# A change to a kernel

A Trainium2 kernel in raw Bass. Each change is traced through the code before it is run; then its result is given, and at the end why.

## The inputs

From the reference program:

~~~python
D_MODEL = 1024
BATCH = 1
SEQ = 256
DEPTH = 1
CHUNK = 64
N_META = 16
SB_BLOCK = 128
HEAD_DIM = 64
SB_HEADS = D_MODEL // 128
RW_HEADS = D_MODEL // 128
C_SB = SB_HEADS * HEAD_DIM
C_RW = RW_HEADS * HEAD_DIM
W_LORA = 64
A_LORA = 64
V_LORA = 32
G_LORA = 160
RW_COLS = 3 * C_RW + W_LORA + A_LORA + G_LORA
IN_COLS = 3 * C_SB + RW_COLS + 2 * D_MODEL
FFN_HIDDEN = ((8 * D_MODEL // 3 + 255) // 256) * 256
RMS_EPS = 1e-6
GN_EPS = 64e-5
DEPTH_2 = 2
N_MIX_HEADS = D_MODEL // HEAD_DIM
A_Q_HEADS = N_MIX_HEADS // 2
A_KV_HEADS = 2
B_Q_HEADS = N_MIX_HEADS - A_Q_HEADS
B_KV_HEADS = 2
MIX_WIDTH = (A_Q_HEADS + B_Q_HEADS) * HEAD_DIM
QA_W = A_Q_HEADS * HEAD_DIM
KVA_W = A_KV_HEADS * HEAD_DIM
QB_W = B_Q_HEADS * HEAD_DIM
KVB_W = B_KV_HEADS * HEAD_DIM
IN_WIDTH = QA_W + 2 * KVA_W + QB_W + 2 * KVB_W
SPLITS = [QA_W, QA_W + KVA_W, QA_W + 2 * KVA_W, QA_W + 2 * KVA_W + QB_W,
          QA_W + 2 * KVA_W + QB_W + KVB_W]
BLOCK = 128
WINDOW = 128
GRID_W = 64
def setup_inputs(seed=0):
    out = dict(first_inputs(seed))
    for name, value in second_inputs(seed + 1).items():
        if name != "x":
            out[name + "_2"] = value
    return out
def setup_inputs(seed=0):
    import zlib
    import numpy as np
    out = dict(_drawn_inputs(seed))
    spreads = {}
    factors = {'w_up': 3.917,
     'a0': 4.467,
     'k_k': 3.899,
     'k_a': 2.988,
     'ln_x_w': 3.396,
     'ln_x_b': 3.059,
     'qn_g_2': 8.0,
     'kn_g_2': 8.0,
     'sink_2': 8.0,
     'gn_a_g_2': 6.753,
     'gn_b_g_2': 7.287,
     'peer_u_2': 2.932}
    for name, (base, spread) in spreads.items():
        noise = np.random.default_rng([zlib.crc32(name.encode()), seed]).standard_normal(out[name].shape)
        drawn = base * np.exp(spread * noise) if base else spread * noise
        out[name] = __import__('jax').numpy.asarray(drawn.astype(out[name].dtype))
    for name, factor in factors.items():
        out[name] = (out[name] * factor).astype(out[name].dtype)
    return out
~~~

## The kernel

This version passes the check below. Parts that the changes do not touch are left out, as marked.

~~~python
from contextlib import ExitStack
import numpy as np
import concourse.bass as bass
from concourse import mybir
F32 = mybir.dt.float32
U32 = mybir.dt.uint32
F32R = mybir.dt.float32r
BF = mybir.dt.bfloat16
HF = mybir.dt.float16
GATE = 2.0 ** 15
ALU = mybir.AluOpType
ACT = mybir.ActivationFunctionType
# ... lines 13 to 85 left out
    def up(self, key, *steps, by=1):
        if self.make and key not in self.sem:
            self.sem[key] = self.make(key)
        self.n[key] = self.n.get(key, 0) + by
        for x in steps:
            assert self.make or x not in self.at, x
            assert not self.make or self.at[x] == (key, self.n[key]), x
            self.at[x] = (key, self.n[key])
        return self.sem.get(key), by
    def to(self, *step):
        assert not self.make or step in self.at, step
        return self.at.get(step, ("", 0))
# ... lines 98 to 102 left out
    def wait_ge(self, key, n):
        if self.s.make and n > self.past.get(key, 0):
            self.past[key] = n
            if key not in self.s.sem:
                self.s.sem[key] = self.s.make(key)
            self.e.wait_ge(self.s.sem[key], n)
# ... lines 109 to 111 left out
def stream(d):
    out = []
    both, pool, dve = ("dve", "pool"), ("pool", "pool"), ("dve", "dve")
    def add(name, src, cut=True, dims=None, low=both):
# ... lines 116 to 133 left out
    for l in range(2):
        for i in range(3):
            for g in range(4):
                src = d["w_in_2"][l, g * 256:(g + 1) * 256, i * 512:(i + 1) * 512]
                add(("win", l, i, g), src.rearrange("(k p) n -> p k n", p=128), dims=2,
                    low=both if (i, g) < (0, 2) else pool)
# ... lines 140 to 164 left out
        self.i, self.name, self.src, self.cut = i, name, src, cut
# ... lines 166 to 170 left out
        self.low = low
# ... lines 172 to 184 left out
class Memory:
    def __init__(self, T, PB, d, out, kept):
        self.T, self.PB, self.d, self.kept = T, PB, d, kept
# ... lines 188 to 192 left out
        for i, (name, src, cut, dims, low) in enumerate(stream(d)):
            self.units.append(Unit(self, i, name, src, cut, dims, low, g))
            g += 2 if cut else 0
        ar = self.ar
        self.Hv = H[:, :].rearrange("p (t n) -> p t n", t=2)
# ... lines 198 to 202 left out
        self.HT = [T[n][:, 0:2048].rearrange("p (c t) -> p c t", c=8) for n in ("HTh", "HTl")]
        self.scr = ar(0, 1024)
        self.xs = ar(1024, 3072).rearrange("p (i n) -> p i n", i=3)
        self.tok = ((self.meta, 16), (self.Hv[:, 0, :], 128), (self.Hv[:, 1, :], 128))
# ... lines 207 to 235 left out
        self.XN = ar(0, 2048).rearrange("p (t n) -> p t n", t=2)
        self.SG = [ar(2048 + i * 256, 256) for i in range(2)]
        self.AC = [[T[n][:, i * 256:(i + 1) * 256] for n in ("WH", "WL")] for i in range(2)]
        self.TY = [ar(30000 + i * 256, 256) for i in range(2)]
# ... lines 240 to 311 left out
    def K(self, n, i):
        o, w = PACK[n]
        return self.pk[:, o + i:o + i + 1]
# ... lines 315 to 318 left out
        return self.WM[i][0:n, k * 8 * n:(k + 1) * 8 * n].rearrange("p (h t) -> p h t", h=8)
    def mask(self, nm, n, hs, off=0):
        return self.C(nm)[0:n, off:off + n].unsqueeze(1).to_broadcast([n, hs, n])
    def parity(self, mv, par):
        return mv.rearrange("p (f two) t -> p f two t", two=2)[:, :, par, :]
    def heads(self, psum, n):
        return psum[0:n, 0:4 * n].rearrange("p (f t) -> p f t", f=4)
ALL = slice(None)
T1 = 4 * NT
M, A, S = ALU.mult, ALU.add, ALU.subtract
# ... lines 329 to 334 stand in the diff
RB = {1: (0, 1), 2: (6, 7)}
RK = {1: (2, 3), 2: (0, 1)}
YB = {1: (2, 3), 2: (6, 7)}
Y0B = {0: (2, 3), 1: (4, 5), 2: (4, 1)}
GATE_BANK = (0, 1, 2, 0, 1, 7, 7, 7, 6, 7, 0, 1, 2, 3, 0, 1)
RAW_GATES = 5
Z_BANK = (0, 1, 2, 3, 0, 1, 2, 3)
SIDE = 4
DECAY = float(np.exp(np.float32(-0.5)))
VB = [(4, 0, 128), (5, 128, 128), (6, 256, 16)]
# ... lines 345 to 347 left out
def tensor(e, s, m):
    w, units, PB = Waits(e, s), Units(m), m.PB
    free = {b: [] for b in range(8)}
    turn = [0]
    def bank():
        turn[0] = (turn[0] + 1) % 4
        return turn[0]
    def emptied(b):
        for step in free[b]:
            w.wait_ge(*s.to(*step))
# ... lines 358 to 363 left out
    def tp(o, i):
        n = i.shape[0]
        return e.transpose(o, i, m.C("ident")[0:n, 0:n])
    def warm(b, n):
        emptied(b)
        for _ in range(n):
            mm(PB[b][:, 0:256], m.one[:, 0:128], m.one, True, True)
    def product(u, o, moving, ready, *steps):
        for c in range(8):
            g = u.g[c // 4]
            w.wait_ge(*s.to("lo", g))
            w.wait_ge(*s.to(*ready(c)))
# ... lines 376 to 380 left out
    def projected(u, rows, lo, step, b=None):
        b = bank() if b is None else b
        emptied(b)
        product(u, PB[b][0:rows, 0:NT - lo], lambda c: m.pair(m.XT, ALL, c, slice(lo, NT)), lambda c: ("xt", c), step)
        return b
    w.wait_ge(*s.to("ident"))
    warm(7, 40)
    for c in range(8):
        b = c % 4
        emptied(b)
        w.wait_ge(*s.to("xs"))
        for i, (o, n) in enumerate(BLK):
            x = tp(PB[b][:, o:o + n], m.xs[0:n, i, c * 128:(c + 1) * 128])
        x.then_inc(*s.up("xt_ps", ("xt_ps", c)))
        free[b] = [("xt", c)]
    def rw_tile(n):
        i, rows = RWS[n]
        b = projected(units.take("rw", i), rows, 0, ("rw_ps", n))
        free[b] = [("shift_in", n)]
    def lora(f):
        cs = slice(f * 128, (f + 1) * 128)
        for k, (name, r) in enumerate((("sw", PAR[0]), ("aa", PAR[1]))):
            b = SIDE + (2 * f + k) % 4
            emptied(b)
# ... lines 405 to 407 left out
            free[b] = [(name, f)]
    def head_sums(name, src, ready, done):
        for f in range(4):
            b = SIDE + f
            emptied(b)
            w.wait_ge(*s.to("const"))
            w.wait_ge(*s.to(ready))
            mm(PB[b][:, 0:NT], m.C("bones"), src[:, f, :], True, True).then_inc(*s.up("heads_ps", (name, f)))
            free[b] = [(done, f)]
    def row_tile(a, i, b):
        o, n = BLK[i]
        emptied(b)
        for f in range(4):
            x = tp(PB[b][0:n, f * 128:(f + 1) * 128], (m.BT, m.KT, m.VR)[a][:, f, o:o + n])
        x.then_inc(*s.up("nn_ps", ("nn_ps", a, i)))
        free[b] = [("nn", a, i)]
    for n in range(15):
# ... lines 425 to 427 left out
        elif n == 10:
            head_sums("kk_ps", m.RN, "kk2", "kkn")
    for f in range(4):
        b = projected(units.take("q", f), 128, 16, ("q_ps", f))
        free[b] = [("q", f)]
    for f in range(4):
        b, cs = SIDE + f, slice(f * 128, (f + 1) * 128)
        emptied(b)
# ... lines 436 to 439 left out
        free[b] = [("gt", f)]
    for f in range(4):
        b = projected(units.take("k", f), 128, 0, ("k_ps", f))
        free[b] = [("k", f)]
        if f == 1:
            head_sums("bv_ps", m.RK, "pr", "bv")
        elif f == 2:
            for i in range(3):
                row_tile(2, i, SIDE + i)
    def values(g):
        u = units.take("v", g)
        for k in range(2):
            c = 2 * g + k
            for b, o, n in VB:
                emptied(b)
# ... lines 455 to 458 left out
    def att_z(h):
        w.wait_ge(*s.to("kz"))
        w.wait_ge(*s.to("k", 3))
        for k in (h, h + 1):
            emptied(Z_BANK[k])
# ... lines 464 to 470 left out
        for k in (h, h + 1):
            free[Z_BANK[k]] = [("zm", k)]
    def att_c(h):
# ... lines 474 to 476 left out
        emptied(b)
# ... lines 478 to 484 left out
        free[b] = [("c2", h)]
# ... lines 486 to 503 left out
        free[b] = [("vs", i)]
# ... lines 505 to 508 left out
        free[b] = [("ga_raw" if g < RAW_GATES else "ga", g)]
# ... lines 510 to 521 left out
        free[b] = [("ysb", b)]
# ... lines 523 to 582 left out
    def y0_state(i):
        s0, n = BLK[i]
        w.wait_ge(*s.to("st", i - 1))
        for f in range(4):
            for par in range(2):
                b = Y0B[i][par]
                x = mm(PB[b][0:n, f * 64:f * 64 + 64], m.AT[PAR[par], f, s0:s0 + n], m.ST[PAR[par], f, :], False, f == 3)
                if f == 3:
                    x.then_inc(*s.up("state_ps", ("y0_ps", i, par)))
                    free[b] = [("y0", i, par)]
    def solved(i, b):
        n = BLK[i][1]
        emptied(b)
# ... lines 596 to 600 left out
        free[b] = [("u", i)]
    def state_rows(i, b):
        n = BLK[i][1]
        emptied(b)
# ... lines 605 to 607 left out
    def state_solved(i, b):
# ... lines 609 to 614 left out
        free[b] = [("st", i)]
    def yt_state(i):
        s0, n = BLK[i]
        for par in range(2):
            emptied(YB[i][par])
# ... lines 620 to 629 left out
    def yt_solved(i):
        n = BLK[i][1]
        w.wait_ge(*s.to("u", i))
        for par in range(2):
# ... lines 634 to 637 left out
            free[YB[i][par]] = [("yt", i, par)]
    for lv in range(1, 7):
# ... lines 640 to 642 left out
        elif lv == 5:
            solved(0, 3)
        elif lv == 6:
# ... lines 646 to 674 left out
    for b in (4, 5):
        emptied(b)
# ... lines 677 to 680 left out
        free[b] = [("yc", b)]
    for _ in range(2):
        gate()
    for b in (6, 7):
        emptied(b)
# ... lines 686 to 690 left out
        free[b] = [("gn_ln", b)]
    gate()
    for name, g in SIDES:
# ... lines 694 to 696 left out
        for k in range(2):
            b = 2 * g % 4 + k
            if side == 0:
                emptied(b)
# ... lines 701 to 705 left out
            free[b] = [("mixed", g, side, k)]
    def rows_product(take, lhsT, nk, ready, banks, name, late=None):
        for c in range(nk):
# ... lines 709 to 712 left out
            for hf in range(2):
                g = u.g[hf]
                for t in range(2):
                    b = banks[t, hf]
                    emptied(b)
                    w.wait_ge(*s.to("lo", g))
                    w.wait_ge(*s.to(*ready(c)))
# ... lines 720 to 722 left out
                    elif c == nk - 1:
                        x.then_inc(*s.up("part", (name, t, hf)))
    def emptied_by(banks, name):
        for (t, k), b in banks.items():
            free[b] = [(name, t, k)]
    rows_product(lambda c: units.take("out", c), lambda c: m.pair(m.HT, ALL, c, ALL), 8, lambda c: ("mx", c), OUT, "out_ps")
    emptied_by(OUT, "h1")
    def turned(tag, src, ready, chunks, banks, low=True):
        for c in chunks:
            b = banks[c % len(banks)]
            emptied(b)
            for t in range(2):
                w.wait_ge(*s.to(*ready(t, c // 4)))
# ... lines 736 to 743 stand in the diff
            u = units.take("fin", 2 * j + side)
            if side == 0:
                emptied(b)
            product(u, PB[b][:, side * 256:side * 256 + 256], lambda c: m.pair(m.HT, ALL, c, ALL),
                    lambda c: ("turn", "ffn", c), ("fin_ps", j, side))
        free[b] = [("up", j)]
    def ffn_out(j):
        u = units.take("fout", j)
        for hf in range(2):
            g = u.g[hf]
            for t in range(2):
                b = OUT[t, hf]
                emptied(b)
# ... lines 757 to 760 left out
                    x.then_inc(*s.up("part", ("part", g), *([("ffn_ps", t, hf)] if j == 21 else []),
                                     *([("act_out", j)] if hf else [])))
                elif j == 21:
                    x.then_inc(*s.up("part", ("ffn_ps", t, hf)))
    for j in range(23):
        if j < 22:
            ffn_in(j)
        if j:
            ffn_out(j - 1)
    emptied_by(OUT, "h2")
# ... lines 771 to 777 stand in the diff
                c = 2 * g + k
                for t in range(2):
                    emptied(b0 + t)
                    w.wait_ge(*s.to("lo", u.g[k]))
                    w.wait_ge(*s.to("turn", ("in", l), c))
                    x = mm3(PB[b0 + t][:, :], m.pair(m.HT, ALL, c, slice(t * 128, (t + 1) * 128)), u.part(k), c == 0, c == 7)
                    if t == 1:
                        x.then_inc(*s.up("part", ("part", u.g[k]), *([("pj_ps", l, i, t)] if c == 7 else [])))
                    elif c == 7:
                        x.then_inc(*s.up("part", ("pj_ps", l, i, t)))
                    if c == 7:
                        free[b0 + t] = [("pj", l, i, t)]
        def turn_tile(f, b, ready):
            emptied(b)
            w.wait_ge(*s.to(*ready))
            for t in range(2):
                x = tp(PB[b][:, t * 128:(t + 1) * 128], m.QP[:, t, f * 128:(f + 1) * 128])
            x.then_inc(*s.up("turn_ps", ("qt_ps", l, f)))
            free[b] = [("qt", l, f)]
# ... lines 797 to 805 left out
        def at_scores(h):
            g, kv, j = h // 8, h % 8 // 4, h % 4
            r, b, f = PAR[kv], h % 2, 5 * g
            emptied(b)
# ... lines 810 to 814 left out
            free[b] = [("nmx", l, h)] if g else [("px", l, h)]
        def at_turn(h):
            i, b = h % 3, 2 + h % 2
            emptied(b)
            w.wait_ge(*s.to("px", l, h))
            for t in range(2):
                for k in range(2):
                    x = tp(PB[b][:, k * 256 + t * 128:k * 256 + t * 128 + 128], m.PX[i][:, t * 256 + k * 128:t * 256 + k * 128 + 128])
            x.then_inc(*s.up("score_ps", ("pt_ps", l, h)))
            free[b] = [("pt", l, h)]
        def at_pv(h):
# ... lines 826 to 829 left out
            for t in range(2):
                b = 6 - 2 * g + t
                emptied(b)
# ... lines 833 to 835 left out
                if hh == 7:
                    free[b] = [("o", l, b)]
            x.then_inc(*s.up("score_ps", ("pv_ps", l, h)))
        def out_product(n):
            hf, g = WO[n]
            u = units.take("wo", l, hf, g)
            for k in range(2):
                c = 2 * g + k
                for t in range(2):
                    b = OB[t, hf]
                    emptied(b)
                    w.wait_ge(*s.to("lo", u.g[k]))
                    w.wait_ge(*s.to("turn", ("oa" if c < 4 else "ob", l), c))
                    x = mm3(PB[b][:, :], m.pair(m.HT, ALL, c, slice(t * 128, (t + 1) * 128)), u.part(k), c == 0, c == 7)
                    if t == 1:
                        x.then_inc(*s.up("part", ("part", u.g[k]), *([(("wo_ps", l), t, hf)] if c == 7 else [])))
                    elif c == 7:
                        x.then_inc(*s.up("part", (("wo_ps", l), t, hf)))
        def turn_out(tag, chunks, banks):
            g = 0 if tag == "oa" else 1
            turned((tag, l), m.OS, lambda t, k: ("os", l, g, 1), chunks, banks)
        for h in range(18):
# ... lines 858 to 865 left out
            if 1 <= h <= 16:
                at_turn(h - 1)
                if h > 2:
                    warm((h - 1) % 2, 5)
            if h == 17:
                out_product(0)
            if h >= 2:
                at_pv(h - 2)
        turn_out("oa", (2, 3), OA)
        for n in (1, 2, 3):
            out_product(n)
        turn_out("ob", range(4, 8), OBT)
        for n in range(4, 8):
            out_product(n)
# ... lines 880 to 886 stand in the diff
        def scores(a):
            b = 2 + a % 2
            emptied(b)
            w.wait_ge(*s.to("keys", l))
            w.wait_ge(*s.to("qe", l, a))
            for t in range(2):
                x = mm(PB[b][:, t * 128:(t + 1) * 128], m.QB[a % 2][:, t * 128:(t + 1) * 128], m.KS[:, a, :], True, True)
            x.then_inc(*s.up("peer_ps", ("key_ps", l, a)))
            free[b] = [("scored", l, a)]
        for a in range(16):
            expert_product(units.take("wq", l, a), a % 2, ("qe_ps", l, a))
            free[a % 2] = [("qe", l, a)]
# ... lines 899 to 901 left out
        def u_step(j):
            b = 4 + j % 4
            expert_product(units.take("u", l, j), b, ("u_ps", l, j))
            free[b] = [("act", l, j)]
        def g_mm(q):
            b = q % 4
            emptied(b)
# ... lines 909 to 913 left out
            free[b] = [("gated", l, 0, q)]
        for j in range(64):
            u_step(j)
            if j == 54:
                for p in range(3):
                    emptied(p)
                    w.wait_ge(*s.to("sel", l))
                    for t in range(2):
                        x = tp(PB[p][:, t * 128:(t + 1) * 128], m.SEL[:, p, t, :])
                    x.then_inc(*s.up("turn_ps", ("it_ps", l, p)))
                    free[p] = [("it", l, p)]
# ... lines 925 to 927 left out
        for j in range(128):
            u = units.take("v", l, j)
            for hf in range(2):
                g = u.g[hf]
                for t in range(2):
                    b = OUT[t, hf]
                    emptied(b)
# ... lines 935 to 940 left out
                    elif j == 127:
                        x.then_inc(*s.up("part", (("v_out", l), t, hf)))
        emptied_by(OUT, ("pre", l, 1))
        if l == 0:
            warm(2, 25)
            warm(3, 25)
def scalar(e, s, m):
    w, units, PB, sm = Waits(e, s), Units(m), m.PB, m.sm
    def split_high(n):
        for u in units.ahead(n):
            for k in range(2):
# ... lines 952 to 955 left out
                e.copy(u.hi[k], u.half[k]).then_inc(*s.up("hi", ("hi", g)))
# ... lines 957 to 959 left out
    def fn(o, a, f, bias=None, scale=1.0, acc=None):
        kw = {"scale": scale}
        if bias is not None:
            kw["bias"] = bias
        if acc is not None:
            kw["accum_out"] = acc
        return e.activation(o, a, f, **kw)
# ... lines 967 to 970 left out
    e.dma_start(m.Hv, m.d["x"].rearrange("b (t p) n -> p (b t) n", p=128)).then_inc(*s.up("x_in", ("x",), by=16))
# ... lines 972 to 984 left out
    for c in range(8):
        w.wait_ge(*s.to("xt_ps", c))
        fn(m.XT[0][:, c, :], PB[c % 4][:, 0:NT], ACT.Copy, scale=m.K("norm_mix", c)).then_inc(*s.up("xt_hi", ("xt_hi", c)))
# ... lines 988 to 991 left out
    def rw_tile(n):
# ... lines 993 to 997 left out
        e.copy(m.PBF[0:rows, k, 1:273], PB[b][0:rows, 0:NT]).then_inc(*s.up("shift_in", ("shift_in", n)))
    w.wait_ge(*s.to("oka"))
    for n in range(15):
# ... lines 1001 to 1004 left out
        elif 4 <= n < 8:
            f = n - 4
            for k, (name, dst) in enumerate((("sw", m.SW), ("aa", m.AA))):
                w.wait_ge(*s.to(name + "_ps", f))
                bias = m.K("a0" if k else "w0", f)
                fn(dst[:, f, :], PB[SIDE + (2 * f + k) % 4][:, 0:NT], ACT.Sigmoid, bias=bias).then_inc(*s.up("loras", (name, f)))
        if 5 <= n < 9:
            f = n - 5
            w.wait_ge(*s.to("rw", 1 + f))
            fn(m.KK[:, f, :], m.KR[:, f, :], ACT.Copy, scale=m.K("k_k", f)).then_inc(*s.up("keys", ("kk", f)))
            w.wait_ge(*s.to("kk", f))
            fn(m.RN[:, f, :], m.KK[:, f, :], ACT.Square).then_inc(*s.up("keys", *([("kk2",)] if f == 3 else [])))
        if 9 <= n < 13:
            f = n - 9
            w.wait_ge(*s.to("aa", f))
            x = fn(m.KM[:, f, :], m.AA[:, f, :], ACT.Identity, scale=m.K("k_a", f), bias=m.oka[:, f:f + 1])
# ... lines 1021 to 1025 left out
    for f in range(4):
# ... lines 1027 to 1033 left out
        elif f == 1:
            w.wait_ge(*s.to("kk_ln"))
            fn(m.TMP[3], m.TMP[3], ACT.Exp, scale=-0.5).then_inc(*s.up("roots", ("kk_root",)))
        elif f == 2:
            w.wait_ge(*s.to("cum"))
            fn(m.RTf, m.TMP[4], ACT.Exp, scale=-DECAY).then_inc(*s.up("decays", ("decay_r",)))
            fn(m.ATf, m.TMP[0], ACT.Exp, scale=-DECAY).then_inc(*s.up("decays", ("decay_a",)))
    fn(m.KTf, m.TMP[4], ACT.Exp, scale=DECAY).then_inc(*s.up("decays"))
    fn(m.EM, m.CM, ACT.Exp, scale=-DECAY).then_inc(*s.up("decays", ("decay",)))
    def row_tile(a, i, b):
        n = BLK[i][1]
        w.wait_ge(*s.to("nn_ps", a, i))
        e.copy(m.NN[0:n, a, i, :], PB[b][0:n, :]).then_inc(*s.up("rows", ("nn", a, i)))
    for f in range(4):
        take("k", f)
        b = bank()
        if f == 0:
            for k in range(4):
                w.wait_ge(*s.to("gt_ps", k))
                e.copy(m.GT[:, k, :], PB[SIDE + k][:, 0:256]).then_inc(*s.up("loras", ("gt", k)))
        w.wait_ge(*s.to("k_ps", f))
        e.copy(m.kT[:, f, 0:NT], PB[b][:, 0:NT]).then_inc(*s.up("qkv", ("k", f)))
    for i in range(3):
        row_tile(2, i, SIDE + i)
    def att_e(h):
        w.wait_ge(*s.to("za", h))
        fn(m.SPb[h], m.SPb[h], ACT.Exp, scale=-1.0).then_inc(*s.up("sticks", ("ze", h)))
    def att_l(h):
        w.wait_ge(*s.to("ze", h))
        fn(m.SPb[h], m.SPb[h], ACT.Ln, bias=1.0).then_inc(*s.up("sticks", ("zl", h)))
# ... lines 1064 to 1078 left out
    for i, (b, o, n) in enumerate(VB):
        w.wait_ge(*s.to("v_ps"))
        e.copy(m.vS[0:n, i, :], PB[b][0:n, :]).then_inc(*s.up("qkv", ("vs", i)))
    gates = iter(range(16))
    def gate():
# ... lines 1084 to 1086 left out
        if g < RAW_GATES:
            e.copy(m.GA[:, g, :], PB[GATE_BANK[g]][:, 0:NQ]).then_inc(*s.up("gates_raw", ("ga_raw", g)))
# ... lines 1089 to 1101 left out
    for b in (6, 7):
        w.wait_ge(*s.to("ysb_ps", 7))
        src = PB[b][:, :].rearrange("p (f t) -> p f t", f=2)
        e.copy(m.YSB[:, 2 * (b - 6):2 * (b - 6) + 2, :], src).then_inc(*s.up("sticks", ("ysb", b)))
# ... lines 1106 to 1109 left out
    def level(i, lv):
        n = BLK[i][1]
        for q in range(2):
            b = q if i == 1 else 2 + q
            w.wait_ge(*s.to("p_ps", i, lv, q))
            e.copy(m.mat(i, Pk)[:, 4 * q:4 * q + 4, :], m.heads(PB[b], n)).then_inc(*s.up("powers", ("p", i, lv, q)))
    def right_side(i):
        n = BLK[i][1]
        for par in range(2):
            y = m.Y0[0:n, :].rearrange("p (f two v) -> p f two v", f=4, two=2)[:, :, par, :]
            w.wait_ge(*s.to("y0_ps", i, par))
            e.copy(y, PB[Y0B[i][par]][0:n, 0:256].rearrange("p (f v) -> p f v", f=4)).then_inc(*s.up("states", ("y0", i, par)))
    def solved(i, b):
        n = BLK[i][1]
        w.wait_ge(*s.to("u_ps", i))
        e.copy(m.UU[0:n, :], PB[b][0:n, :]).then_inc(*s.up("states", ("u", i)))
    def outputs(i):
        o, n = BLK[i]
        for par in range(2):
            w.wait_ge(*s.to("yt_ps", i, par))
            src = PB[YB[i][par]][PAR[par], :].rearrange("p (f t) -> p f t", f=4)
            e.copy(m.YT[PAR[par], :, o - 16:o - 16 + n], src).then_inc(*s.up("outputs", ("yt", i, par)))
    for lv in range(1, 7):
# ... lines 1133 to 1135 left out
        elif lv == 5:
            solved(0, 3)
        elif lv == 6:
            w.wait_ge(*s.to("st_ps", 0))
            w.wait_ge(*s.to("sc"))
            for f in range(4):
                x = fn(m.ST[:, f, :], PB[3][:, f * 64:f * 64 + 64], ACT.Copy, scale=m.SC[:, f, 0:1])
# ... lines 1143 to 1157 left out
    for b in (6, 7):
        w.wait_ge(*s.to("var_ps", b))
        cs = slice(512 * (b - 6), 512 * (b - 6) + 512)
        fn(m.yt2[:, cs], PB[b][:, :], ACT.Ln, bias=m.gne, scale=1.0 / 64).then_inc(*s.up("roots", ("gn_ln", b)))
    w.wait_ge(*s.to("gn_ln", 7))
    fn(m.yt2, m.yt2, ACT.Exp, scale=-0.5).then_inc(*s.up("roots", ("gn_root",)))
    gate()
    def mix(g):
        for k in range(2):
            w.wait_ge(*s.to("sum", g, k))
            e.copy(m.HT[0][:, 2 * g + k, :], m.mt[k][:, 0:256]).then_inc(*s.up("mix_hi", ("mh", g, k)))
# ... lines 1169 to 1176 left out
    def squares(n):
        root_table()
        for t, k in HALVES:
            cs = slice(k * 512, (k + 1) * 512)
            w.wait_ge(*s.to(f"h{n}", t, k))
            fn(m.XN[:, t, cs], m.Hv[:, t, cs], ACT.Square, acc=m.SQ[:, k, t:t + 1]).then_inc(*s.up("squares", (f"sq{n}", t, k)))
    def turned(tag, chunks, banks, gain=None):
        for c in chunks:
            p, h = PB[banks[c % len(banks)]][:, 0:256], m.HT[0][:, c, :]
            w.wait_ge(*s.to("turn_ps", tag, c))
# ... lines 1187 to 1207 stand in the diff
        w.wait_ge(*s.to("fin_ps", j, 1))
        if j > 1:
            w.wait_ge(*s.to("act_lo", j - 2))
        fn(m.SG[j % 2], PB[j % 4][:, 0:256], ACT.Silu).then_inc(*s.up("silu", ("silu", j)))
        w.wait_ge(*s.to("up", j))
        if j > 1:
            w.wait_ge(*s.to("act_out", j - 2))
        e.copy(m.AC[j % 2][0], m.SG[j % 2]).then_inc(*s.up("act_hi", ("act_hi", j)))
    for j in range(23):
        if j < 22:
# ... lines 1218 to 1228 left out
    for l in range(2):
        if l == 0:
            turned_biased(("in", 0), "lig", "lib", None)
        else:
            turned_biased(("in", 1), "g20", "b20", ("exp", 0))
# ... lines 1234 to 1253 left out
        for f in range(4):
            w.wait_ge(*s.to("qt_ps", l, f))
            e.copy(m.QT[:, f, :], PB[f][:, 0:256]).then_inc(*s.up("qkv2", ("qt", l, f)))
        for t in range(2):
            w.wait_ge(*s.to("k_rope", l, t))
            e.copy(m.PJ[:, t, 640:768], PB[6 + t][:, 128:256]).then_inc(*s.up("qkv2", *([("va", l)] if t else [])))
        qb = [m.QP[:, t, 640:1152].rearrange("p (j k e) -> p k j e", j=4, k=2) for t in range(2)]
        for t in range(2):
            src = PB[6 + t][:, 256:512].rearrange("p (j e) -> p j e", j=4)
            e.copy(qb[t][:, 0, :, :], src).then_inc(*s.up("qkv2", ("pj", l, 1, t)))
        take("win", l, 2, 0)
        take("win", l, 2, 1)
        def second_group():
            for t in range(2):
                w.wait_ge(*s.to("pj_ps", l, 2, t))
                src = PB[4 + t][:, 0:256].rearrange("p (j e) -> p j e", j=4)
                e.copy(qb[t][:, 1, :, :], src).then_inc(*s.up("qkv2"))
                e.copy(m.QP[:, t, 1152:1280], PB[4 + t][:, 256:384]).then_inc(*s.up("qkv2", *([("qb", l)] if t else [])))
                e.copy(m.PJ[:, t, 1408:1536], PB[4 + t][:, 384:512]).then_inc(*s.up("qkv2", ("pj", l, 2, t), *([("vb", l)] if t else [])))
        def at_scores(h):
# ... lines 1274 to 1276 left out
            for t in range(2):
# ... lines 1278 to 1280 left out
                x = fn(m.PX[i][:, t * 256:(t + 1) * 256], sv[:, t, :], ACT.Exp, bias=m.nmx[:, h, t:t + 1],
                       scale=0.125 if g else m.rs[:, t, h:h + 1], acc=m.den[:, h, t:t + 1])
                x.then_inc(*s.up("soft", *([("px", l, h)] if t else [])))
        for h in range(18):
            if h == 2:
                second_group()
            elif h == 9:
                split_high(units.i + 3)
            elif h == 13:
# ... lines 1290 to 1295 left out
            if 9 <= h <= 16:
                w.wait_ge(*s.to("pt_ps", l, h - 1))
                w.wait_ge(*s.to("pv_ps", l, h - 4))
                e.copy(m.PT[(h - 1) % 3], PB[2 + (h - 1) % 2][:, :]).then_inc(*s.up("soft", ("pt", l, h - 1)))
            if h in (15, 16):
                turned(("oa", l), [h - 15], OA, f"gn{l}")
# ... lines 1302 to 1304 left out
        turned(("oa", l), (2, 3), OA, f"gn{l}")
# ... lines 1306 to 1314 left out
        turned(("ob", l), range(4, 8), OBT, f"gn{l}")
# ... lines 1316 to 1318 left out
        turned_biased(("exp", l), f"g1{l}", f"b1{l}", ("in", l))
        def scored(a):
            w.wait_ge(*s.to("key_ps", l, a))
            e.copy(m.SCO[:, a, :], PB[2 + a % 2][:, 0:256]).then_inc(*s.up("queries", ("scored", l, a)))
        for a in range(16):
# ... lines 1324 to 1327 left out
            w.wait_ge(*s.to("turn", ("exp", l), 7))
            e.copy(m.QB[a % 2], PB[a % 2][:, 0:256]).then_inc(*s.up("queries", ("qe", l, a)))
# ... lines 1330 to 1358 left out
        def w_split(j):
# ... lines 1360 to 1362 left out
            e.copy(m.AC[j % 2][0], m.AW[:, j, :]).then_inc(*s.up("w_hi", ("w_hi", l, j)))
# ... lines 1364 to 1369 left out
    for t, k in HALVES:
        cs = slice(k * 512, (k + 1) * 512)
        w.wait_ge(*s.to("y_out", t, k))
        e.dma_start(m.out[:, t, cs], m.Hv[:, t, cs]).then_inc(*s.up("out", ("out", t, k), by=16))
    w.wait_ge(*s.to("out", 1, 1))
    e.nop()
def vector(e, s, m):
    w, units, PB, sm, C, K = Waits(e, s), Units(m), m.PB, m.sm, m.C, m.K
    latest = ["setup"]
    tt = e.tensor_tensor
    def up(key, *steps):
        latest[0] = key
        return s.up(key, *steps)
    def own():
        w.wait_ge(*s.now(latest[0]))
    def ts(o, a, s1, s2, op0, op1=None):
        return e.tensor_scalar(o, a, s1, None, op0) if op1 is None else e.tensor_scalar(o, a, s1, s2, op0, op1)
# ... lines 1387 to 1407 left out
    for i, (x, n) in enumerate(m.tok):
        w.wait_ge(*s.to("sq0", i))
        ts(sm[0:n, 4 + i:5 + i], sm[0:n, i:i + 1], 1.0 / 1024, 1e-6, M, A).then_inc(*up("norms", *([("ms0",)] if i == 2 else [])))
# ... lines 1411 to 1414 left out
    for i, (x, n) in enumerate(m.tok):
        ts(m.xs[0:n, i, :], x, sm[0:n, 8 + i:9 + i], None, M).then_inc(*up("norms", *([("xs",)] if i == 2 else [])))
    for c in range(8):
        w.wait_ge(*s.to("xt_hi", c))
        stt(m.XT[1][:, c, :], PB[c % 4][:, 0:NT], K("norm_mix", c), m.XT[0][:, c, :].bitcast(F32), M, S).then_inc(*up("xt_lo", ("xt", c)))
    e.memset(m.PBF[:, :, 0:1], 0.0).then_inc(*up("setup", ("zero",)))
    o = PACK["k_a"][0]
    ts(m.oka, m.pk[:, o:o + 4], -1.0, 1.0, M, A).then_inc(*up("setup", ("oka",)))
    TMP = m.TMP
    cv = m.CUM[:, :, 16:NT].rearrange("p f (b t) -> p f b t", b=2)
    def shifted(n):
# ... lines 1426 to 1432 left out
        stt(m.RW[0:rows, i, :], m.DT[0:rows, :], m.pk[0:rows, o:o + 1], m.PBF[0:rows, k, 1:273], M, A).then_inc(*up("shift", ("rw", n)))
    def scan(f):
        w.wait_ge(*s.to("const"))
        w.wait_ge(*s.to("sw", f))
        e.tensor_tensor_scan(m.CUM[:, f, :], C("scan"), m.SW[:, f, :], 0.0, M, A).then_inc(*up("decay"))
    for n in range(15):
# ... lines 1439 to 1441 left out
        if n == 11:
            own()
            e.tensor_copy(m.CM, m.CUM[:, :, 79:208:128]).then_inc(*up("decay"))
            for f in range(4):
                w.wait_ge(*s.to("kk_ps", f))
                ts(m.RN[:, f, :], PB[SIDE + f][:, 0:NT], 1e-24, None, ALU.max).then_inc(*up("decay", ("kkn", f)))
# ... lines 1448 to 1459 left out
    for f in range(4):
        stt(m.RK[:, f, :], m.R0[:, f, :], K("r_k", f), m.KM[:, f, :], M, M).then_inc(*up("decay", *([("pr",)] if f == 3 else [])))
# ... lines 1462 to 1485 left out
    def att_z(h):
        w.wait_ge(*s.to("z_ps", h))
        own()
        tt(m.ZM[h], PB[Z_BANK[h]][:, 0:416], C("zneg"), A).then_inc(*up("logits", ("zm", h)))
        own()
        stt(m.SPb[h], m.ZM[h], -1.0, m.ZM[h], M, ALU.max).then_inc(*up("logits", ("za", h)))
    def att_s(h):
        w.wait_ge(*s.to("zl", h))
        stt(m.SPb[h], m.ZM[h], 0.0, m.SPb[h], ALU.max, A).then_inc(*up("logits", ("zs", h)))
# ... lines 1495 to 1509 left out
    def masked(name, i, dst, banks, nm):
        n = BLK[i][1]
        for par in range(2):
            w.wait_ge(*s.to(name + "_ps", i, par))
            own()
            tt(m.parity(m.mat(i, dst), par), m.heads(PB[banks[par]], n), m.mask(nm, n, 4), M).then_inc(*up("blocks", (name, i, par)))
    for i in range(3):
# ... lines 1517 to 1522 left out
        tt(m.mat(i, XTk), m.mat(i, XTk), m.mask("ident", n, 8), A).then_inc(*up("blocks"))
        own()
        tt(m.mat(i, Xk), m.mat(i, Xk), m.mask("ident", n, 8), A).then_inc(*up("blocks"))
        own()
        tt(m.mat(i, Nk), m.mat(i, MTk), m.mask("lvT", n, 8, 128), M).then_inc(*up("blocks", ("n", i, 1)))
    def level(i, lv):
        n = BLK[i][1]
        final = lv == (3 if n == 16 else 6)
        for q in range(2):
            hs, b, b2 = slice(4 * q, 4 * q + 4), (4 if i == 1 else 6) + q, (0 if i == 1 else 2) + q
            x, xt = m.mat(i, Xk)[:, hs, :], m.mat(i, XTk)[:, hs, :]
            if not final:
                w.wait_ge(*s.to("x_up_ps", i, lv, q))
                own()
                tt(x, x, m.heads(PB[b2], n), A).then_inc(*up("blocks", ("x_up", i, lv, q)))
            w.wait_ge(*s.to("xt_up_ps", i, lv, q))
            own()
            done = [("n", i, lv + 1)] if final and q else []
            tt(xt, xt, m.heads(PB[b], n), A).then_inc(*up("blocks", ("xt_up", i, lv, q), *done))
# ... lines 1542 to 1555 left out
    tt(m.ST, m.ST, PB[5][:, 0:256].rearrange("p (f v) -> p f v", f=4), A).then_inc(*up("blocks"))
# ... lines 1557 to 1560 left out
    for b in (4, 5):
# ... lines 1562 to 1564 left out
        stt(m.YC[:, cs], PB[b][:, :], -1.0 / 64, m.yt2[:, cs], M, A).then_inc(*up("centre", ("yc", b)))
# ... lines 1566 to 1569 left out
    for f in range(4):
        own()
        ts(m.ycv[:, f, :], m.ycv[:, f, :], K("ln_x_w", f), K("ln_x_b", f), M, A).then_inc(*up("centre"))
    own()
    tt(m.ycv, m.ycv, m.BV[:, :, 16:NT], A).then_inc(*up("centre"))
# ... lines 1575 to 1578 left out
    def mix(g):
# ... lines 1580 to 1588 left out
        for k in range(2):
            tt(m.mt[k][:, 0:256], m.mt[k][:, 0:256], m.mt[k][:, 256:512], A).then_inc(*up("mix", ("sum", g, k)))
        for k in range(2):
            c = 2 * g + k
            w.wait_ge(*s.to("mh", g, k))
            tt(m.HT[1][:, c, :], m.mt[k][:, 0:256], m.HT[0][:, c, :].bitcast(F32), S).then_inc(*up("mix", ("mx", c)))
# ... lines 1595 to 1602 left out
    def add_to_h(n, name):
        for t, k in HALVES:
            hs = m.Hv[:, t, k * 512:(k + 1) * 512]
            w.wait_ge(*s.to(name, t, k))
            tt(hs, PB[OUT[t, k]][:, :], hs, A).then_inc(*up("residual", (f"h{n}", t, k)))
    def rms(n):
        w.wait_ge(*s.to(f"sq{n}", 1, 1))
        own()
        tt(sm[:, 60:62], m.SQ[:, 0, :], m.SQ[:, 1, :], A).then_inc(*up("norms"))
        own()
        ts(sm[:, 62:64], sm[:, 60:62], 1.0 / 1024, 1e-6, M, A).then_inc(*up("norms", (f"ms{n}",)))
# ... lines 1614 to 1616 left out
    def turned(tag, chunks, banks, gain):
        for c in chunks:
            h = m.HT[0][:, c, :].bitcast(F32)
            w.wait_ge(*s.to("turn_hi", tag, c))
            stt(m.HT[1][:, c, :], PB[banks[c % len(banks)]][:, 0:256], K(gain, c), h, M, S).then_inc(*up("turn", ("turn", tag, c)))
    def turned_biased(tag, gain, bias, *done):
        def low(c):
            w.wait_ge(*s.to("turn_hi", tag, c))
            x = tt(m.HT[1][:, c, :], m.TY[c % 2], m.HT[0][:, c, :].bitcast(F32), S)
            x.then_inc(*up("turn", ("turn", tag, c), *(done if c == 7 else ())))
        for c in range(8):
# ... lines 1628 to 1634 stand in the diff
    add_to_h(1, "out_ps")
    rms(1)
# ... lines 1637 to 1643 stand in the diff
            take("fin", 2 * j + 1)
            w.wait_ge(*s.to("silu", j))
            tt(m.SG[j % 2], m.SG[j % 2], PB[j % 4][:, 256:512], M).then_inc(*up("act", ("up", j)))
            w.wait_ge(*s.to("act_hi", j))
            tt(m.AC[j % 2][1], m.SG[j % 2], m.AC[j % 2][0].bitcast(F32), S).then_inc(*up("act", ("act_lo", j)))
        if j:
            take("fout", j - 1)
    add_to_h(2, "ffn_ps")
    rms(2)
    w.wait_ge(*s.to("nfin"))
    for t, k in HALVES:
        cs = slice(k * 512, (k + 1) * 512)
        stt(m.XN[:, t, cs], m.Hv[:, t, cs], sm[:, 64 + t:65 + t], m.nfin[:, cs], M, M).then_inc(*up("norms", (("xn2",), t, k)))
    def layer_norm(n, src, name, piece=None):
# ... lines 1658 to 1670 left out
        ts(sm[:, 100:102], m.MV[:, :, 1], 1e-5, None, A).then_inc(*up("stats", ("var_eps", n)))
# ... lines 1672 to 1674 left out
        for t, k in HALVES:
            cs = slice(k * 512, (k + 1) * 512)
            x = ts(m.Hv[:, t, cs], src[:, t, cs], m.MV[:, t, 0:1], sm[:, 102 + t:103 + t], S, M)
            x.then_inc(*up("norms", ("hn", n, t, k)))
    def gain_step(i, tag, bc, n):
        t, half = i % 2, i // 2
        w.wait_ge(*s.to("turn_ps", tag, 7))
        w.wait_ge(*s.to("bc", n))
        w.wait_ge(*(s.to("gain", tag, t) if half else s.to("turn", tag, 7)))
        x = tt(m.Hv[:, t, :], m.Hv[:, t, :], bc[:, half * 1024:half * 1024 + 1024], (M, A)[half])
        x.then_inc(*up("gains", ("gained", tag, t) if half else ("gain", tag, t)))
    layer_norm(0, m.XN, ("xn2",))
    e.tensor_copy(m.IOT, C("iota").unsqueeze(2).to_broadcast([128, 128, 2])).then_inc(*up("setup"))
    own()
    for l in range(2):
# ... lines 1690 to 1696 left out
        def mean(h0, h1, step):
            own()
            ts(m.s2[:, :, h0:h1], m.ss[:, :, h0:h1], 1.0 / 64, 1e-6, M, A).then_inc(*up("rope", (step, l)))
        def rotate(t, h0, h1, src, which, *done):
# ... lines 1701 to 1711 left out
            tt(heads(QK[:, t, cs], n), heads(src, n), co, M).then_inc(*up("rope", *done))
        def q_sum():
            own()
            for t in range(2):
                qp = QP[:, t, 0:512].rearrange("p (j k e) -> p k j e", j=4, k=2)
                q3, r3 = heads(QK[:, t, 0:512], 8), heads(QR[:, t, 0:512], 8)
                for k in range(2):
                    js = slice(4 * k, 4 * k + 4)
                    tt(qp[:, k, :, :], q3[:, js, :], r3[:, js, :], A).then_inc(*up("rope", *([("qa", l)] if t and k else [])))
        def k_sum():
            own()
            for t in range(2):
                tt(QK[:, t, 512:640], QK[:, t, 512:640], QR[:, t, 512:640], A).then_inc(*up("rope"))
# ... lines 1725 to 1741 left out
        for t in range(2):
            w.wait_ge(*s.to("pj", l, 0, t))
            e.tensor_reduce(m.ss[:, t, 0:8], heads(PJ[:, t, 0:512], 8), AXX, A).then_inc(*up("rope"))
# ... lines 1745 to 1750 left out
        ts(m.s2[:, :, 0:8], m.rs[:, :, 0:8], -0.125, None, M).then_inc(*up("rope"))
        own()
        ts(m.rs[:, :, 0:8], m.rs[:, :, 0:8], 0.125, None, M).then_inc(*up("rope", ("q_scale", l)))
# ... lines 1754 to 1762 left out
        ts(m.sk8, m.bcs[:, o + 128:o + 136], 8.0, None, M).then_inc(*up("scores"))
        def at_scores(h):
# ... lines 1765 to 1768 left out
            if g:
                stt(m.WS[i], C("negd"), 8.0 * 2.0 ** -(hh + 1), src, M, A).then_inc(*up("scores"))
# ... lines 1771 to 1774 left out
            if g:
                tt(m.mxv[:, h, :], m.mxv[:, h, :], m.sk8[:, hh:hh + 1].to_broadcast([128, 2]), ALU.max).then_inc(*up("scores"))
                own()
                ts(m.nmx[:, h, :], m.mxv[:, h, :], -0.125, None, M).then_inc(*up("scores", ("nmx", l, h)))
# ... lines 1779 to 1782 left out
        def over(g):
            dg = m.den[:, 8 * g:8 * g + 8, :]
            own()
            if g:
                w.wait_ge(*s.to("snk", l))
                tt(dg, dg, m.snk[:, 8:16, :], A).then_inc(*up("heads"))
# ... lines 1789 to 1797 left out
        def head_mean(g, t):
            cs, hs = slice(g * 512, (g + 1) * 512), slice(g * 8, g * 8 + 8)
            w.wait_ge(*s.to("o_sq", l, g, t))
            e.tensor_reduce(m.s16[:, t, hs], h8(m.OS[:, t, cs]), AXX, A).then_inc(*up("heads"))
            if t:
                own()
                ts(m.v16[:, :, hs], m.s16[:, :, hs], 1.0 / 64, 1e-6, M, A).then_inc(*up("heads", ("o_ms", l, g)))
# ... lines 1805 to 1813 left out
        for h in range(18):
# ... lines 1815 to 1836 left out
            elif h == 15:
                own()
                sink = m.bcs[:, o + 128:o + 136].unsqueeze(2).to_broadcast([128, 8, 2])
                tt(m.snk[:, 8:16, :], m.nmx[:, 8:16, :], sink, A).then_inc(*up("scores", ("sinks", l)))
# ... lines 1841 to 1891 left out
        def pairs(h):
            own()
            for t in range(2):
# ... lines 1895 to 1897 left out
                tt(cv, va, vb, A).then_inc(*up("top"))
            own()
            top16([(m.TS[:, t, h, :], m.PU[:, t, h, :], m.CAND[t], m.REP[t]) for t in range(2)], 256)
        def places():
            own()
            e.tensor_copy(m.I16f, m.IUf).then_inc(*up("places"))
            ts(m.PA[:, 0:256], m.PUf, 4, None, ALU.logical_shift_right).then_inc(*up("places"))
            ts(m.PA[:, 256:512], m.PUf, 15, None, ALU.bitwise_and).then_inc(*up("places"))
# ... lines 1906 to 1923 left out
        def gate_sums():
            w.wait_ge(*s.to("gexp", l))
            e.tensor_reduce(m.GS, m.GV, AXX, A).then_inc(*up("places"))
# ... lines 1927 to 2002 left out
    for t, k in HALVES:
        cs, bs = slice(k * 512, (k + 1) * 512), slice(1024 + k * 512, 1536 + k * 512)
        if (t, k) != (1, 0):
            w.wait_ge(*s.to("hn", 4, t, k))
            tt(m.Hv[:, t, cs], m.Hv[:, t, cs], m.BC2[:, cs], M).then_inc(*up("last"))
            own()
            tt(m.Hv[:, t, cs], m.Hv[:, t, cs], m.BC2[:, bs], A).then_inc(*up("last", ("y_out", t, k)))
def gpsimd(e, s, m):
# ... lines 2011 to 2025 left out
    def tables(l):
        co = m.C("cos").rearrange("p (t e) -> p t e", t=2)
        si = m.C("sin").rearrange("p (t a s i) -> p t a s i", t=2, a=2, s=2)
        for k in range(2):
            gain = m.bcs[:, 136 * l + 64 * k:136 * l + 64 * k + 64]
            ga = gain.rearrange("p (a s i) -> p a s i", a=2, s=2)
            rs = m.RS[:, k, :, :].rearrange("p t (a s i) -> p t a s i", a=2, s=2)
            tt(m.RC[:, k, :, :], co, gain.unsqueeze(1).to_broadcast([128, 2, 64]), M).then_inc(*s.up("tables"))
# ... lines 2034 to 2053 left out
    w.wait_ge(*s.to("xn1", 1, 1))
# ... lines 2055 to 2065 left out
    for l in range(2):
# ... lines 2067 to 2069 left out
        w.wait_ge(*s.to("turn", ("in", l), 7))
# ... lines 2071 to 2077 left out
        w.wait_ge(*s.to("turn", ("ob", l), 7))
# ... lines 2079 to 2094 left out
    w.wait_ge(*s.to("hn", 4, 1, 0))
    tt(m.Hv[:, 1, 0:512], m.Hv[:, 1, 0:512], m.BC2[:, 0:512], M).then_inc(*s.up("last_pool", ("y_gain",)))
    w.wait_ge(*s.to("y_gain"))
    tt(m.Hv[:, 1, 0:512], m.Hv[:, 1, 0:512], m.BC2[:, 1024:1536], A).then_inc(*s.up("last_pool", ("y_out", 1, 0)))
# ... lines 2099 to 2138 left out
        PB = [ctx.enter_context(nc.psum_tensor(f"pb{i}", [128, 512], F32)) for i in range(8)]
# ... lines 2140 to 2142 left out
        for engine in (tensor, scalar, vector, gpsimd, sync):
# ... lines 2144 to 2225 left out
~~~

## The check

Each version is built for the chip and then run in the instruction-level simulator with its race detector on. The run must end, and the outputs must be finite and agree with the reference within bounds. A version can fail by a data race, a semaphore race, a deadlock, NaN or inf, wrong values, a read of memory that it has not written, or a refusal by the build. The simulator fills memory that was never written with NaN and refuses most reads of bytes that still belong to an earlier tile.

## Change 1, to the kernel above

~~~diff
--- before.py
+++ after.py
@@ -329,6 +329,7 @@
 HALVES = [(t, k) for k in range(2) for t in range(2)]
 OUT = {(t, hf): 4 + 2 * t + hf for t in range(2) for hf in range(2)}
 OB = {(0, 0): 6, (0, 1): 0, (1, 0): 7, (1, 1): 1}
+NORMED = {"ffn": ((1, 2, 3, 4, 5, 6), 7), "in": ((0, 1, 2, 3, 6, 7), 5), "exp": ((2, 3, 4, 5, 6, 7), 1)}
 FOUR, OA, OBT = (0, 1, 2, 3), (3, 2), (2, 3, 4, 5)
 MTk, LTk, Xk, XTk, Pk, Nk = range(6)
 RBk, RKk = Xk, Pk
@@ -736,8 +737,23 @@
                 x = tp(PB[b][:, t * 128:(t + 1) * 128], src[:, t, c * 128:(c + 1) * 128])
             x.then_inc(*s.up("turn_ps", ("turn_ps", tag, c)))
             free[b] = [("turn" if low else "biased", tag, c)]
+    def turned_normed(kind, tag, src, ready, done):
+        banks, other = NORMED[kind]
+        for c in range(8):
+            b = banks[c % 6]
+            if c == 6:
+                warm(other, 8)
+            elif c == 7:
+                warm(other, 3)
+            emptied(b)
+            for t in range(2):
+                w.wait_ge(*s.to(*ready(t, c // 4)))
+                x = tp(PB[b][:, t * 128:(t + 1) * 128], src[:, t, c * 128:(c + 1) * 128])
+            x.then_inc(*s.up("turn_ps", ("turn_ps", tag, c)))
+            free[b] = [(step, tag, c) for step in done]
+        warm(other, 3)
     warm(2, 25)
-    turned("ffn", m.XN, lambda t, k: ("xn1", t, k), range(8), FOUR)
+    turned_normed("ffn", "ffn", m.XN, lambda t, k: ("xn1", t, k), ("turn",))
     def ffn_in(j):
         b = j % 4
         for side in range(2):
@@ -771,7 +787,7 @@
     warm(2, 50)
     warm(3, 50)
     for l in range(2):
-        turned(("in", l), m.Hv, lambda t, k: ("hn", 2 * l, t, k), range(8), FOUR, low=False)
+        turned_normed("in", ("in", l), m.Hv, lambda t, k: ("hn", 2 * l, t, k), ("biased", "turn_hi"))
         def project(i, g, b0):
             u = units.take("win", l, i, g)
             for k in range(2):
@@ -880,7 +896,7 @@
         emptied_by(OB, ("pre", l, 0))
         warm(2, 20)
         warm(3, 20)
-        turned(("exp", l), m.Hv, lambda t, k: ("hn", 2 * l + 1, t, k), range(8), FOUR, low=False)
+        turned_normed("exp", ("exp", l), m.Hv, lambda t, k: ("hn", 2 * l + 1, t, k), ("biased", "turn_hi"))
         def expert_product(u, b, step):
             emptied(b)
             product(u, PB[b][:, 0:256], lambda c: m.pair(m.HT, ALL, c, ALL), lambda c: ("turn", ("exp", l), c), step)
@@ -1187,21 +1203,24 @@
             x = e.copy(h, p) if gain is None else fn(h, p, ACT.Copy, scale=m.K(gain, c))
             x.then_inc(*s.up("turn_hi", ("turn_hi", tag, c)))
     def turned_biased(tag, gain, bias, prev):
+        banks = NORMED[tag[0]][0]
         for c in range(8):
-            p, h, ty = PB[c % 4][:, 0:256], m.HT[0][:, c, :], m.TY[c % 2]
+            p, h, ty = PB[banks[c % 6]][:, 0:256], m.HT[0][:, c, :], m.TY[c % 2]
+            w.wait_ge(*s.to("turn_ps", tag, c))
+            if c == 0 and prev:
+                w.wait_ge(*s.to("turn", prev, 7))
             if c % 2:
-                w.wait_ge(*s.to("turn_ps", tag, c))
                 if c > 1:
                     w.wait_ge(*s.to("turn", tag, c - 2))
-                elif prev:
-                    w.wait_ge(*s.to("turn", prev, 7))
                 fn(ty, p, ACT.Identity, scale=m.K(gain, c), bias=m.K(bias, c)).then_inc(*s.up("biased", ("biased", tag, c)))
-            w.wait_ge(*s.to("biased", tag, c))
-            e.copy(h, ty).then_inc(*s.up("turn_hi", ("turn_hi", tag, c)))
+                w.wait_ge(*s.to("biased", tag, c))
+                e.copy(h, ty).then_inc(*s.up("turn_hi", ("turn_hi", tag, c)))
+            else:
+                fn(h, p, ACT.Identity, scale=m.K(gain, c), bias=m.K(bias, c)).then_inc(*s.up("turn_hi", ("turn_hi", tag, c)))
     squares(1)
     w.wait_ge(*s.to("ms1"))
     fn(sm[:, 64:66], sm[:, 62:64], ACT.Sqrt).then_inc(*s.up("roots", ("root1",)))
-    turned("ffn", range(8), FOUR, "norm_ffn")
+    turned("ffn", range(8), NORMED["ffn"][0], "norm_ffn")
     def ffn_in(j):
         take("fin", 2 * j)
         take("fin", 2 * j + 1)
@@ -1628,7 +1647,7 @@
             if c % 2 == 0:
                 w.wait_ge(*s.to("turn_ps", tag, c))
                 own()
-                ts(m.TY[0], PB[c % 4][:, 0:256], K(gain, c), K(bias, c), M, A).then_inc(*up("biased_dve", ("biased", tag, c)))
+                ts(m.TY[0], PB[NORMED[tag[0]][0][c % 6]][:, 0:256], K(gain, c), K(bias, c), M, A).then_inc(*up("biased_dve", ("biased", tag, c)))
             if c:
                 low(c - 1)
         low(7)
@@ -1637,7 +1656,7 @@
     for t, k in HALVES:
         cs = slice(k * 512, (k + 1) * 512)
         ts(m.XN[:, t, cs], m.Hv[:, t, cs], sm[:, 64 + t:65 + t], None, M).then_inc(*up("norms", ("xn1", t, k)))
-    turned("ffn", range(8), FOUR, "norm_ffn")
+    turned("ffn", range(8), NORMED["ffn"][0], "norm_ffn")
     for j in range(23):
         if j < 22:
             take("fin", 2 * j)
~~~

### Trace

1. The diff, hunk by hunk.
 - The constants gain `NORMED`: six rotating banks plus one "other" bank for each of ffn, in and exp.
 - Tensor gains `turned_normed`, which transposes into `banks[c % 6]`, warms `other`, and frees a bank on the steps in `done`. It is used for ffn with `("turn",)`, and for in and exp with `("biased", "turn_hi")`.
 - Scalar `turned_biased` changes its banks and moves the `prev` wait to c == 0. For even c it now writes `HT[0]` straight from PSUM, with no wait on `biased`.
 - Vector `turned_biased` changes the bank in the `ts` that writes `TY[0]`. Both ffn `turned` calls take the new banks.

2. Do all three engines agree on banks? For "in", the banks for c = 0..7 are 0,1,2,3,6,7,0,1. Scalar uses `PB[banks[c % 6]]` with `tag[0]` = "in". Vector uses `PB[NORMED[tag[0]][0][c % 6]]`. At c=4 all three give bank 6, and at c=7 bank 1. For ffn, both `turned` calls index `banks[c % len(banks)]` with length 6: c=0 is bank 1, c=5 bank 6, c=6 bank 1. They agree.

3. Are the newly used banks free?
 - ffn: banks 4 to 7 carry `("h1", t, k)` from `emptied_by(OUT, "h1")`, so `emptied` covers both the transposes and `warm(7, ...)`.
 - in, l=0: banks 5, 6 and 7 carry `h2`. For l=1 they carry `(("pre", 0, 1), t, k)`.
 - exp: banks 6, 7 and 1 carry `("pre", l, 0)`, and banks 4 and 5 carry the "ob" turn steps.
 - The warm writes do not change `free`. Later writers of those banks are TensorE too, whose matmuls complete in program order according to the Trainium skill's TensorE page, and each new group starts afresh. Nothing is overwritten while it is still needed.

4. Is a rotated bank released only after both readers? In "in", c=6 reuses bank 0, whose free list is `("biased", tag, 0)` and `("turn_hi", tag, 0)`. For even c, `biased` comes from vector's `ts` and `turn_hi` from scalar's `fn`, which are the two PSUM readers. For odd c=7 on bank 1 the earlier entry is c=1: scalar's Identity read gives `biased`, and its copy reads `TY[1]`. Both steps exist under those names, so the release holds.

5. Can the new waits form a cycle? Transpose 6 waits for steps of c=0. Scalar c=0 waits for `turn_ps` 0 and the earlier `prev` turn. Vector c=0 waits for `turn_ps` 0. Odd c=3 on scalar waits for `("turn", tag, 1)`, which vector issues in its c=2 trip after `turn_hi` 1. Each wait points to an earlier c or to an earlier stage of the same c, so no deadlock appears.

6. Is `HT[0][:, c, :]` safe to overwrite by scalar at even c? `turn_ps` c follows `hn` on vector and all earlier TensorE products, so old readers on both engines are behind it. The `("turn", prev, 7)` wait at c == 0 also covers vector's earlier low parts. The operands are legal too: ScalarE reads PSUM and writes SBUF with per-partition scale and bias. No hazard remains on that write.

7. Which waits went away with the removed lines? Formerly every c had `w.wait_ge(*s.to("biased", tag, c))` before `e.copy(h, ty)`. For even c, `biased` is raised by vector's own `ts(m.TY[0], ...)`. So `turn_hi` c used to imply that vector's `TY[0]` write had completed. The even branch now is only `fn(h, p, ACT.Identity, ...)` after `turn_ps`, and its `turn_hi` says nothing about `TY[0]`.

8. Does vector have another wait before it reads `TY[0]`? The reader is `low(c)`: `w.wait_ge(*s.to("turn_hi", tag, c))`, then `tt(m.HT[1][:, c, :], m.TY[c % 2], ...)`. It contains no `own()`. Running the vector loop for ("in", 0):
 - c=0: wait `turn_ps` 0, `own()`, `ts` into `TY[0]` raising `biased_dve`; no low.
 - c=1: no `ts`; `low(0)` waits `turn_hi` 0, then reads `TY[0]`.
 Between that write and that read the only wait is `turn_hi` 0, which scalar raises from `turn_ps` 0 alone (`prev` is None here). On vector and scalar nothing waits there for the `biased_dve` increment.

9. Middle and last trips. At c=2, `own()` comes before the `ts`, so it covers earlier work only. Then `low(1)` runs, and in trip 3 `low(2)` waits `turn_hi` 2 only. For c=6: `ts`, `low(5)`, then in trip 7 `low(6)` after `turn_hi` 6. Scalar's odd trips wait `("turn", tag, c - 2)` with odd indices, and TensorE's waits on `biased` 0 and 1 concern old steps. No path carries `biased` c to `low(c)` for even c. Odd c is sound, because scalar waits `biased` c before its copy.

10. Does queue order on VectorE cover it? The Trainium skill's VectorE page says that the pipeline drain does not make a same-engine read after write safe, and reports stale reads without a semaphore. The kernel's own style matches: `rms` puts `own()` between its dependent operations. So the `TY[0]` write and the read in `low(0)` are unordered accesses to the same SBUF bytes.

11. A second place: at even c, scalar's `fn(h, p, ...)` and vector's `ts(m.TY[0], PB[...])` both wait only for `turn_ps` c and read the same bank and partitions. The PSUM page counts ScalarE and VectorE reads of one bank × quadrant as a collision. Formerly scalar read `TY` there. Whether the simulator reports two reads is not shown, but this belongs to the same class.

12. Weighing: bank bookkeeping, HT reuse and wait order close. The lost `biased` wait leaves `TY[0]` unordered on vector at every even c, on every schedule, first at ("in", 0) c=0. The unordered reads of one PSUM bank are the lesser point. The race detector is expected to report the `TY[0]` pair as a data race.

Verdict before the run: it fails with a data race (chance of passing: 7 in 100).

### Result

The version failed with a data race.

~~~text
PsumBankConflict: PSUM bank conflict (core 0): DVE READ(pb0) and the earlier Activation READ(pb0) both use PSUM bank 0, partitions 0-31, and nothing orders them: the earlier instruction is Activation instruction #501 and engine DVE is only synchronized with Activation instructions through #500.
Prior Instruction I-19101 : ACT Activation wait:S[s_turn_ps]>=9 out=[dt.float32r@HTh_set:[[2176, 128], [1, 256]]] in=[dt.float32@pb0_set:[[512, 128], [1, 256]], dt.float32@pk_set+83:[[139, 128], [1, 1]], dt.float32@pk_set+75:[[139, 128], [1, 1]], 0] func=ActivationFunctionType.Identity  update:S[s_turn_hi]++1
Current Instruction I-24072 : DVE TensorScalarPtr wait:S[s_turn_ps]>=9 out=[dt.float32@arena_set+30000:[[32768, 128], [1, 256]]] in=[dt.float32@pb0_set:[[512, 128], [1, 256]], dt.float32@pk_set+75:[[139, 128], [1, 1]], dt.float32@pk_set+83:[[139, 128], [1, 1]]] op0=AluOpType.mult reverse0=False op1=AluOpType.add reverse1=False apply_transpose=False is_tensor_scalar_addr=False is_scalar_tensor_tensor=False is_tensor_tensor_scan=False negate_second_output=False  update:S[s_biased_dve]++1
~~~

## Trying a fix

Step 11 found this: both reads of pb0 wait only for s_turn_ps>=9, transpose 0 of ("in", 0), and DVE is synchronized through #500, not #501. The even branch must wait for `biased`; that orders the two reads and also closes the `TY[0]` gap of steps 7 to 10.

~~~diff
--- before.py
+++ after.py
@@ -1217,4 +1217,5 @@
                 e.copy(h, ty).then_inc(*s.up("turn_hi", ("turn_hi", tag, c)))
             else:
+                w.wait_ge(*s.to("biased", tag, c))
                 fn(h, p, ACT.Identity, scale=m.K(gain, c), bias=m.K(bias, c)).then_inc(*s.up("turn_hi", ("turn_hi", tag, c)))
     squares(1)
~~~

Vector reads the bank and writes `TY[0]`, raises `biased`, and only then does scalar read the bank; `turn_hi` again implies that `TY[0]` is complete before `low(c)`. Vector's `ts` for c needs only `turn_ps` c and `low` of earlier c, so no cycle arises. The bank rotation and the direct PSUM read stay. The remaining risk is a conflict on the new banks 4 to 7 in left-out lines, which the first message could have hidden. Chance of passing: 88 in 100.

The patched version passed the check.

The run confirms that this wait satisfies the check; the patched version was not run on a chip. The patch cures the fault, and the bank rotation and ScalarE's direct read stay. It gives up the overlap of the two reads at even c. "The even branch must wait for `biased`" is too strong: VectorE could wait for `turn_hi` c before its `ts`, with an `own()` before the even `low(c)`; that form was not run. No run tested the `TY[0]` gap alone.

## Why change 1 failed

The deciding rule is in the message and in the Trainium skill's PSUM page: two engines on one bank and quadrant must be ordered, reads against reads included.

Before the change ScalarE read `TY[0]` in SBUF at even c, after `biased`, and VectorE was that bank's only reader.

A chip would be harmed where the reads overlap: the page reports `PSUM_COLLISION` and mostly wrong data for ScalarE-read with VectorE-read.

The trace in hindsight. Step 11 holds the reported cause, but the trace led with another pair.

Step 12 is false: "The race detector is expected to report the `TY[0]` pair". The report is on bank 0. Its VectorE half is the very `ts` that writes `TY[0]`, issued before the read in `low(0)`, so "the lesser point" is met first.

The result settles step 11's doubt: this simulator does report two reads.

Steps 7 to 10 stand in the code: in the failing version no wait links the even `ts` to `low(c)`. Whether the detector would report that is not run. The patched version lacks the gap, since `turn_hi` there follows `biased` again.

To carry over. When a change lets ScalarE read a PSUM tile directly instead of through another engine's SBUF copy, check whether that other engine still reads the same bank and quadrant with nothing ordering the two reads, since two unordered reads conflict. List also what the dropped wait had ordered for later readers of the copy.
